# A change to a kernel

A Trainium2 kernel in Tile. Each change is traced through the code before it is run; then its result is given, and at the end why.

## The inputs

From the reference program:

~~~python
D_MODEL = 1024
BATCH = 1
SEQ = 512
DEPTH = 2
DEC_BATCH = 1
DEC_SEQ = 1024
PAST_LEN = 128
N_MIXERS = 2
N_A_LAYERS = (DEPTH + 1) // 2
N_B_LAYERS = DEPTH // 2
A_HEADS = 8
A_Q_LORA = 384
A_KV_LORA = 256
A_NOPE = 128
A_ROPE = 64
A_V = 128
A_WIDTH = A_HEADS * A_V
A_IN = A_Q_LORA + A_KV_LORA + A_ROPE + A_WIDTH
ROPE_THETA = 10000.0
Q_BLOCK = 128
B_WIDTH = 2 * D_MODEL
B_GROUPS = 8
B_GROUP_DIM = B_WIDTH // B_GROUPS
B_CHUNK = 128
B_IN = 3 * B_WIDTH
RMS_EPS = 1e-6
LN_EPS = 1e-5
kernel_name = "hybrid_mla_gmlp_encoder"
_first_inputs = setup_inputs
_narrow_inputs = setup_inputs
~~~

The reference program's inputs, by name, type and shape:

~~~text
x_prompt: float32 [1, 512, 1024]
x_sample: float32 [1, 1024, 1024]
norm_g: float32 [2, 1024]
final_g: float32 [1024]
a_w_in: float32 [1, 1024, 1728]
a_q_norm: float32 [1, 384]
a_kv_norm: float32 [1, 256]
a_w_q_up: float32 [1, 384, 1536]
a_w_kv_up: float32 [1, 256, 2048]
a_w_out: float32 [1, 1024, 1024]
b_w_in: float32 [1, 1024, 6144]
b_ln_g: float32 [1, 2048]
b_ln_b: float32 [1, 2048]
b_w_s: float32 [1, 8, 128, 128]
b_b_s: float32 [1, 8, 128]
b_w_out: float32 [1, 2048, 1024]
~~~

## The kernel

This version passes the check below. Parts that the changes do not touch are left out, as marked.

~~~python
from contextlib import ExitStack
import numpy as np
import concourse.bass as bass
import concourse.tile as tile
from concourse import mybir
from concourse.masks import make_identity
F32 = mybir.dt.float32
F32R = mybir.dt.float32r
AF = mybir.ActivationFunctionType
ALU = mybir.AluOpType
AX = mybir.AxisListType
D = 1024
KD = D // 128
# ... lines 14 to 18 left out
C = 512
V_NG0, V_NG1, V_FG, V_QG, V_KVG, V_LG, V_LB = 0, 8, 16, 24, 27, 29, 45
N_VEC = 61
H = 384
LEFT = ("A11", "A12", "S2", "S1", "S3", "S4", "A22")
BANK = "XYXZXZX"
PV = 28
class Weights:
# ... lines 27 to 32 left out
    def _load(self, i):
# ... lines 34 to 38 left out
        t = self.pool.tile([128, 1024], F32, tag="w_raw", bufs=3, name="w_raw")
# ... lines 40 to 42 left out
    def _split(self, i):
        made = self.made.pop(i, None)
        raw, n = made(*self.raw.pop(i, ())) if made else self.raw.pop(i)
        hi = self.pool.tile([128, 1024], F32R, tag="w_hi", bufs=3, name="w_hi")
        lo = self.pool.tile([128, 1024], F32R, tag="w_lo", bufs=3, name="w_lo")
        self.nc.scalar.copy(hi[:, :n], raw[:, :n])
# ... lines 49 to 69 left out
def trunk_kernel(tc, A):
# ... lines 71 to 74 left out
    def open_pool(name, side="left", **kw):
        es_p = ExitStack()
        p = es_p.enter_context(tc.tile_pool(
            name=name, bufs=1, side=side, reuse_waits="tile", **kw))
        opened[name] = es_p
        return p
    def close_pool(name):
        opened.pop(name).close()
    srcs = {}
    for i in range(14):
        srcs["wa", i] = A["wa"][i]
# ... lines 86 to 90 left out
    for G in range(2):
# ... lines 92 to 100 left out
    def step(fn, *keys):
        prog.append((keys, fn))
    st = {}
    def mm_tile(name="mm"):
        return st["ps"].tile([128, C], F32, tag=st["mm"], bufs=4, name=name)
    def big_tile(name="big"):
        return st["ps"].tile([128, 2 * C], F32, tag="big", bufs=2, name=name)
    def tmp(name="tmp", dtype=F32):
        return st["tp"].tile([128, C], dtype, tag="tmp", bufs=5, name=name)
# ... lines 110 to 115 left out
    def split(hi, lo, src):
        act.copy(hi, src)
# ... lines 118 to 122 left out
    def token_pow(ms, n_feat, eps, n=4):
        dve.tensor_scalar(out=ms[:, :n], in0=ms[:, :n], scalar1=1.0 / n_feat, scalar2=eps,
                          op0=ALU.mult, op1=ALU.add)
        r = st["tp"].tile([128, 4], F32, tag="rstd", bufs=4, name="rstd")
        pool_e.tensor_tensor(out=r[:, :n], in0=ms[:, :n], in1=st["mhalf"][:, :n], op=ALU.pow)
        return r
    def ms_tile():
        return st["tp"].tile([128, 4], F32, tag="ms", bufs=2, name="ms")
    def split_tmp(src):
        t = tmp("sh", F32R), tmp("sl", F32R)
# ... lines 133 to 135 left out
        ps = mm_tile("ps_n")
# ... lines 137 to 139 left out
    def norm_r(parts, n_feat, eps=RMS_EPS):
        ps = ones_mm(parts)
        dg = tmp("dg")
# ... lines 143 to 146 left out
    def norm_d(r):
        dg = tmp("dg")
# ... lines 149 to 152 left out
        ps = mm_tile("ps_st")
# ... lines 154 to 159 left out
        ps = mm_tile("ps_bc")
# ... lines 161 to 164 left out
    def sq_acc(acc, src, first, on_dve=False):
        if first:
            s = acc
        elif st["acc_n"] == 4:
            s = st["ap"].tile([128, C], F32, tag="sq", bufs=2, name="sq")
        else:
            s = tmp("sq")
# ... lines 172 to 177 left out
    def vec(i):
        return st["vec"][:, i:i + 1]
    def new_acc():
        return st["ap"].tile([128, C], F32, tag="acc", bufs=st["acc_n"], name="acc")
    def setup():
        st["W"] = Weights(nc, open_pool("w", side="right"), srcs, order, 1, 3)
        st["ps"], st["mm"] = open_pool("psum", space=bass.MemoryType.PSUM), "mm"
        const = open_pool("const")
        st["tp"] = open_pool("tmp")
        st["dram"] = open_pool("dram", space=bass.MemoryType.DRAM)
        st["ident"] = const.tile([128, 128], F32, name="ident")
        make_identity(nc, st["ident"])
        ones = tmp("ones")
        dve.memset(ones[:, :128], 1.0)
        st["onesr"] = const.tile([128, 128], F32R, name="onesr")
        act.copy(st["onesr"], ones[:, :128])
# ... lines 194 to 198 left out
        st["vec"] = const.tile([128, N_VEC], F32, name="vec")
        nc.sync.dma_start(out=st["vec"], in_=A["vec"])
        st["const"] = const
        act.copy(st["mhalf"], st["mhalf"])
        for g in range(3):
            for k in range(KD):
                st["x1d", g, k] = st["dram"].tile([128, C], F32, name=f"x1_{g}_{k}")
# ... lines 206 to 208 left out
    def ksl(k):
        return slice(k * 128, (k + 1) * 128)
    class AIn:
        def __init__(self, b, n_ch):
            self.b, self.n_ch = b, n_ch
        def open_in(self, side):
            st["ip", self.b] = st["ap"] = open_pool("in" + self.b, side=side)
# ... lines 216 to 218 left out
        def load_split(self, k, c, sq_on_dve=False):
            b, ip = self.b, st["ip", self.b]
            acc = st["acc", b, c]
            x = tmp("x")
            nc.sync.dma_start(out=x, in_=xsrc(b, k, c))
            hi = ip.tile([128, C], F32R, name=f"h_hi{k}_{c}")
            lo = ip.tile([128, C], F32R, name=f"h_lo{k}_{c}")
            act.activation(out=hi, in_=x, func=AF.Copy, scale=vec(V_NG0 + k))
            dve.scalar_tensor_tensor(
                out=lo, in0=x, scalar=vec(V_NG0 + k), in1=hi.bitcast(F32),
# ... lines 229 to 231 left out
        def stats0(self, c):
            st["n0", self.b, c] = split_tmp(st.pop(("acc", self.b, c)))
        def stats1(self, c):
            if self.b == "s":
                st["r0", self.b, c] = rstd_of(st.pop(("acc", self.b, c)), D)
            else:
                r = norm_r(st.pop(("n0", self.b, c)), D)
                st["n1", self.b, c] = norm_d(r)
        def stats2(self, c):
            if self.b == "s":
                bc = bcast_rstd(st.pop(("r0", self.b, c)))
            else:
                bc = ones_mm(st.pop(("n1", self.b, c)))
            t = st["ip", self.b].tile([128, C], F32, name=f"rbc{c}")
            act.copy(t, bc)
            st["rbc", self.b, c] = t
        def mm(self, f, c):
            wh, wl = st["W"].get(("wa", f))
            ps = mm_tile()
            mm3(ps, [(wh[:, ksl(k)], wl[:, ksl(k)], *st["h", self.b, k, c]) for k in range(KD)])
            st["aps", self.b, f, c] = ps
        def evac(self, f, c):
            b, n_ch = self.b, self.n_ch
            ps = st.pop(("aps", b, f, c))
            rbc = st["rbc", b, c]
            cc = slice(c * C, (c + 1) * C)
            if f < 5:
                if c == 0:
                    st["raw", b, f] = st["gp", b].tile(
                        [128, n_ch * C], F32, tag="g", bufs=8, name="raw")
                raw = st["raw", b, f][:, cc]
                dve.tensor_tensor(out=raw, in0=ps, in1=rbc, op=ALU.mult)
# ... lines 264 to 267 left out
            elif f == 5:
                kr = tmp("kr")
                dve.tensor_tensor(out=kr, in0=ps, in1=rbc, op=ALU.mult)
                cos, sin = tmp("cos"), tmp("sin")
                nc.sync.dma_start(out=cos, in_=A["cos"][:, cc])
                nc.sync.dma_start(out=sin, in_=A["sin"][:, cc])
                u = tmp("rope")
# ... lines 275 to 284 left out
            else:
                if c == 0:
                    st["gate", b, f - 6] = st["gp", b].tile(
                        [128, n_ch * C], F32, tag="g", bufs=8, name="gate")
                t = tmp("gt")
                dve.tensor_tensor(out=t, in0=ps, in1=rbc, op=ALU.mult)
                act.activation(out=st["gate", b, f - 6][:, cc], in_=t, func=AF.Silu)
        def lat0(self, kv, c):
            st["l0", self.b, kv, c] = split_tmp(st.pop(("lacc", self.b, bool(kv), c)))
        def lat1(self, kv, c):
            n = 256 if kv else 384
            if self.b == "s":
                st["l1", self.b, kv, c] = rstd_of(st.pop(("lacc", self.b, bool(kv), c)), n)
            else:
                st["l1", self.b, kv, c] = norm_d(norm_r(st.pop(("l0", self.b, kv, c)), n))
        def lat2(self, kv, c):
            b = self.b
            bc = (bcast_rstd if b == "s" else ones_mm)(st.pop(("l1", b, kv, c)))
            cc = slice(c * C, (c + 1) * C)
            for f in (3, 4) if kv else (0, 1, 2):
                raw = st["raw", b, f][:, cc]
                dve.scalar_tensor_tensor(out=raw, in0=raw, scalar=vec(V_QG + f), in1=bc,
# ... lines 307 to 312 left out
    def a_in_s():
        a = AIn("s", 2)
        def begin():
            st["gp", "s"] = open_pool("gates", side="right")
            st["lp", "s"] = open_pool("lats", side="right")
            st["krp", "s"] = open_pool("krs")
            a.open_in("left")
            W = st["W"]
            st["w0"] = [[W.pool.tile([128, 1024], F32R, tag="w_" + x, bufs=3, name="w0" + x)
                         for x in ("hi", "lo")] for _ in range(3)]
# ... lines 323 to 333 left out
        def k_step(k, c):
            def fn():
                if c == 0:
                    raw = st["W"].pool.tile([128, 384], F32, tag="w_raw", bufs=3, name="w0raw")
                    nc.sync.dma_start(out=raw, in_=A["wa0"][k])
                a.load_split(k, c, sq_on_dve=(c == 0))
                if c == 0:
                    for f in range(3):
                        split(st["w0"][f][0][:, ksl(k)], st["w0"][f][1][:, ksl(k)], raw[:, ksl(f)])
                if c == 1 and k == 0:
                    t = [big_tile(), big_tile()]
                    for f in range(3):
                        st["aps", "s", f, 1] = t[f // 2][:, (f % 2) * C:(f % 2 + 1) * C]
                if c == 0 or k < 4:
                    for f in range(3):
                        mm_part(f, c, [k])
                elif k == 7:
                    for f in range(3):
                        mm_part(f, c, range(4, 8))
            return fn
        for k in range(KD):
            step(k_step(k, 0))
        for k in range(KD):
# ... lines 357 to 375 left out
        for f in range(3, 14):
            for c in range(2):
                step(lambda f=f, c=c: a.mm(f, c), ("wa", f))
# ... lines 379 to 382 left out
        step(lambda: close_pool("ins"))
    def a_in_p(first):
        a = AIn("p", 1)
        def begin():
            close_pool("lats")
            a.open_in("right")
        prep = [begin] + [lambda k=k: a.load_split(k, 0) for k in range(KD)]
        prep.append(lambda: a.stats0(0))
        def begin2():
            close_pool("krs")
            st["gp", "p"] = open_pool("gatep")
            st["lp", "p"] = st["krp", "p"] = open_pool("latp")
# ... lines 395 to 403 left out
        steps = []
        for f in range(14):
            if f == 12:
                steps += first
            steps.append((lambda f=f: a.mm(f, 0), ("wa", f)))
            steps += [(e,) for e in extra.get(f, [])]
            if f >= 2:
                steps.append((lambda f=f: a.evac(f, 0),))
        return prep, steps
    def attention(b, n_ch):
# ... lines 414 to 416 left out
        def begin():
            ap = st["at", b] = open_pool("att" + b)
# ... lines 419 to 421 left out
        def p_k(h, c):
            def fn():
                wh, wl = st["W"].get(("wh", h))
                ps = mm_tile()
                cc = slice(c * C, (c + 1) * C)
                mm3(ps, [(wh[:, ksl(3 + k)], wl[:, ksl(3 + k)],
                          st["lat", b, 3 + k][0][:, cc], st["lat", b, 3 + k][1][:, cc])
                         for k in range(2)])
                if c == 0:
                    st["k", h] = [st["at", b].tile([128, T], F32R, tag="k" + x, bufs=2, name="k" + x)
                                  for x in "hl"]
                split(st["k", h][0][:, cc], st["k", h][1][:, cc], ps)
            return fn, ("wh", h)
        def p_q(h, c):
            def fn():
                wh, wl = st["W"].get(("wh", h))
                ps = mm_tile()
                cc = slice(c * C, (c + 1) * C)
                mm3(ps, [(wh[:, ksl(k)], wl[:, ksl(k)],
                          st["lat", b, k][0][:, cc], st["lat", b, k][1][:, cc])
                         for k in range(3)])
                st["q", h, c] = [st["at", b].tile([128, C], F32R, tag="q" + x, bufs=2, name="q" + x)
                                 for x in "hl"]
                split(st["q", h, c][0], st["q", h, c][1], ps)
            return fn, ("wh", h)
        def p_qr(p, c):
            cc = slice(c * C, (c + 1) * C)
            def f1():
# ... lines 450 to 454 left out
                qx, qs = st["qx"], st["qs"] = tmp("qx"), tmp("qs")
                act.copy(qx, ps)
# ... lines 457 to 463 left out
            def f3():
                qr = st["qx"]
                dve.tensor_tensor(out=qr, in0=qr, in1=st["qs"], op=ALU.add)
                for e in range(2):
                    t = st["at", b].tile([128, C], F32R, tag="qr", bufs=2 + n_ch, name="qr")
                    s, o = 64 * e, 64 * (1 - e)
                    act.copy(t[s:s + 64], qr[s:s + 64])
# ... lines 471 to 474 left out
        def p_v(p, i):
            def fn():
                wh, wl = st["W"].get(("wp", p))
                ps = mm_tile()
                for e in range(2):
                    tt = ksl(2 * i + e)
                    mm3(ps[:, e * 256:(e + 1) * 256],
                        [(st["lat", b, 3 + k][0][:, tt], st["lat", b, 3 + k][1][:, tt],
                          wh[:, 384 + k * 256:640 + k * 256], wl[:, 384 + k * 256:640 + k * 256])
                         for k in range(2)])
                t = [st["at", b].tile([128, 2, 256], F32R, tag=f"v{x}{i}", bufs=1, name="v" + x)
                     for x in "hl"]
                split(t[0].rearrange("p a b -> p (a b)"), t[1].rearrange("p a b -> p (a b)"), ps)
                st["v", p, i] = t
            return fn, ("wp", p)
        def scores(i):
# ... lines 491 to 493 left out
            for j2 in range(2):
# ... lines 495 to 497 left out
                cc = slice(kc * C, (kc + 1) * C)
# ... lines 499 to 506 left out
        def softmax1(i):
            s = st["s", i]
            sm = st["at", b].tile([128, 4, ns], F32, tag="sm", bufs=4, name="sm")
# ... lines 510 to 513 left out
            pt = st["at", b].tile([128, ns, T], F32, tag="p", bufs=2, name="p")
# ... lines 515 to 524 left out
        def transp(i):
            pt = st.pop(("p", i))[0].rearrange("p a b -> p (a b)")
            out = []
            for hf in range(2):
                ps = mm_tile("pst")
                for j in range(4):
                    pe.transpose(ps[:, ksl(j)], pt[:, ksl(hf * 4 + j)], st["ident"])
                out.append(ps)
            st["pst", i] = out
        def transp_evac(i):
            for j2, ps in enumerate(st.pop(("pst", i))):
                hf, e = (j2, i % 2) if n_ch == 2 else (0, j2)
                if e == 0:
                    st["pt", hf] = [st["at", b].tile([128, 4, 256], F32R, tag=f"pt{x}{hf}", bufs=1,
                                                     name="pt" + x) for x in "hl"]
                hi, lo = (t[:, :, ksl(e)] for t in st["pt", hf])
                split(hi, lo, ps.rearrange("p (a b) -> p a b", a=4))
        def pv(ci):
# ... lines 543 to 545 left out
            mm3(ps, [(st["v", h // 2, kt // 2][0][:, kt % 2, oh],
                      st["v", h // 2, kt // 2][1][:, kt % 2, oh],
                      st["pt", kt // 4][0][:, kt % 4, :], st["pt", kt // 4][1][:, kt % 4, :])
                     for kt in range(4 * n_ch)])
# ... lines 550 to 588 left out
        def main(weave, filler):
# ... lines 590 to 592 left out
            for i in range(n + 2):
                pc = pieces.get(i, [])
                if i >= n and filler:
                    step(*filler.pop(0))
# ... lines 597 to 625 left out
            step(lambda: close_pool("att" + b))
        return first, main
    class AOut:
        def __init__(self, b, n_ch, g0):
            self.b, self.n_ch, self.g0 = b, n_ch, g0
        def split_go(self, h, c):
            t = [st["go_pool"].tile([128, C], F32R, name=f"go{x}{h}") for x in "hl"]
            cc = slice(c * C, (c + 1) * C)
            split(t[0], t[1], st["gate", self.b, h][:, cc])
            st["go", self.b, h, c] = t
        def out(self, f, c):
            g = self.g0 + c
            x = tmp("x")
# ... lines 639 to 641 left out
            mm3(ps, [(wh[:, ksl(k)], wl[:, ksl(k)], *st["go", self.b, k, c]) for k in range(KD)])
# ... lines 643 to 647 left out
        def stats0(self, c):
            g = self.g0 + c
            st["n1", g] = split_tmp(st.pop(("acc1", g)))
        def stats(self, c):
            g = self.g0 + c
            r = norm_r(st.pop(("n1", g)), D)
            pool_e.tensor_copy(st["r1"][:, 4 * g:4 * g + 4], r)
    def b_setup():
        bp = st["b2"] = open_pool("b2", side="right")
# ... lines 657 to 660 left out
        st["h2a"] = open_pool("h2a", side="right")
        st["hq"] = open_pool("hq", side="right")
    def b_dram():
        dp = st["dram"]
        for vu in range(2):
            st["Sv", vu] = dp.tile([128, 4, 4, C], F32, name=f"sv{vu}")
        for i in range(16):
            st["Su", i] = dp.tile([128, 4, C], F32, name=f"su{i}")
        for k in range(KD):
            st["yd", k] = dp.tile([128, C], F32, name=f"yd{k}")
        for G in range(2):
            st["v2d", G] = dp.tile([128, 6, 2048], F32, name=f"v2d{G}")
            for d in range(16):
                st["sd", G, d] = dp.tile([128, 2 * H], F32, name=f"sd{G}_{d}")
    def b_bias(i):
        def fn():
            rs = mm_tile("rs")
            ones = tmp("ones")[:, :128]
            dve.memset(ones, 1.0)
            pe.matmul(rs, ones, st["wsT"][:, i * 4:(i + 1) * 4, :].rearrange("p a b -> p (a b)"),
                      start=True, stop=True)
            bs = tmp("bs")
            nc.sync.dma_start(out=bs, in_=A["bs"][:, i * C:(i + 1) * C].to_broadcast([128, C]))
            for j in range(8):
                d = 8 * i + j
                o = ksl(j // 2)
                dve.scalar_tensor_tensor(out=st["R"][:, d, :], in0=rs[:, o], scalar=vec(V_LB + d),
                                         in1=bs[:, o], op0=ALU.mult, op1=ALU.add)
        return fn
    def sums(o, x11, x12, x21, x22):
        for r, a, b, op in ((1, x21, x22, ALU.add), (0, o[1], x11, ALU.subtract),
# ... lines 692 to 707 stand in the diff
        vu, j = divmod(2 * n, PV)
        i, kt = divmod(j, 4)
        s, blk = AT[LEFT[i]]
        t = st["Sv", vu] if s else A["wv"][vu]
        return t[:, blk, kt:kt + 2, :].rearrange("p a b -> p (a b)")
    def bv_parts(G, q):
        hi, lo = st["W"].get(("bv", G, q // 2))
        o = slice(q % 2 * C, q % 2 * C + C)
        return hi[:, o], lo[:, o]
    def bu_src(G, n, j):
# ... lines 718 to 724 left out
        def m1(t, _):
            x = st["a", n, 1] = t
            o = [st["ws"].tile([128, 1024], F32, tag="su", bufs=4, name="su") for _ in range(2)]
            p = [t[:, h * C:(h + 1) * C] for t in o for h in range(2)]
            y = st.pop(("a", n, 0))
# ... lines 730 to 736 left out
        if j == 2:
            return None, lambda: (st.pop(("su", n)), 1024)
        return None, lambda: (st.pop(("a", n, 1))[:, C:], C)
# ... lines 740 to 742 left out
    def bu_parts(G, n, i):
        o = slice(PLACE[i][1] * C, PLACE[i][1] * C + C)
        return [t[:, o] for t in st["W"].get(bu_key(G, n, i))]
    def b_prep(G):
        Q = {}
        def load():
            for k in range(4):
                Q[k] = st["hq"].tile([128, 4, H], F32, name=f"hQ{k}")
                for j in range(2):
                    t0, t1 = 2 * H * G, 2 * H * (G + 1)
                    while t0 < t1:
                        g, o = divmod(t0, C)
                        h, q = divmod(t0 - 2 * H * G, H)
                        n = min(C - o, H - q, t1 - t0)
                        nc.sync.dma_start(out=Q[k][:, j + 2 * h, q:q + n],
                                          in_=st["x1d", g, k + 4 * j][:, o:o + n])
                        t0 += n
        def rb0(h):
            def fn():
                dg = tmp("dg")[:, :H]
                r = st["r1"][:, 6 * G + 3 * h:6 * G + 3 * h + 3]
                dve.tensor_tensor(out=dg.rearrange("p (a b) -> p a b", a=3),
                                  in0=st["ident"].unsqueeze(1).to_broadcast([128, 3, 128]),
                                  in1=r.unsqueeze(2).to_broadcast([128, 3, 128]), op=ALU.mult)
                t = tmp("sh", F32R), tmp("sl", F32R)
                split(t[0][:, :H], t[1][:, :H], dg)
                st["n2", h] = t
            return fn
        def rb1(h):
            def fn():
                a, b = st.pop(("n2", h))
                ps = mm_tile("ps_n")
# ... lines 775 to 782 stand in the diff
            hl = [t[:, j * H:(j + n) * H].rearrange("p (a b) -> p a b", a=n) for t in st[dst, k]]
            split(hl[0], hl[1], src)
        def first(k):
            def fn():
                q = Q[k]
# ... lines 788 to 794 stand in the diff
                split_to(k, "ga", 0, q[:, 0:2, :])
            return fn
        def second(k):
            def fn():
                q = Q[k]
                dve.tensor_tensor(out=q[:, 2, :], in0=q[:, 3, :], in1=q[:, 2, :], op=ALU.subtract)
                dve.tensor_tensor(out=q[:, 0, :], in0=q[:, 2, :], in1=q[:, 0, :], op=ALU.add)
                split_to(k, "ga", 2, q[:, 0:1, :])
            return fn
        def third(k):
            def fn():
                q = Q[k]
                x = tmp("t1")[:, :H].unsqueeze(1)
                dve.tensor_tensor(out=x, in0=q[:, 3:4, :], in1=q[:, 0:1, :], op=ALU.subtract)
                split_to(k, "ga", 3, x)
            return fn
        def fourth(k):
            def fn():
                q = Q[k]
                st["gb", k] = [st["h2b"].tile([128, 3 * H], F32R, tag=f"gb{e}{k}", bufs=1, name="gb" + e)
                               for e in "hl"]
                split_to(k, "gb", 0, q[:, 2:4, :])
            return fn
        def fifth(k):
            def fn():
                q = Q[k]
                dve.tensor_tensor(out=q[:, 1, :], in0=q[:, 1, :], in1=q[:, 0, :], op=ALU.subtract)
                split_to(k, "gb", 2, q[:, 1:2, :])
            return fn
        return [load] + [rb0(0), rb0(1), rb1(0), rb1(1)], [
            [f(k) for k in range(4)] for f in (first, second, third, fourth, fifth)]
    def right(i, k, o=slice(0, H)):
        t, j = (st["ga", k], i) if i < 4 else (st["gb", k], i - 4)
        return [a[:, j * H + o.start:j * H + o.stop] for a in t]
    def bank(role):
        return st["ps"].tile([128, C], F32, tag="x" if role == "X" else "y", bufs=4, name=role)
    def chain3(ps, lhs, rhs, first, last):
        (lh, ll), (rh, rl) = lhs, rhs
        pe.matmul(ps, lh, rh, start=first, stop=False, skip_group_check=True)
        pe.matmul(ps, lh, rl, start=False, stop=False, skip_group_check=True)
        pe.matmul(ps, ll, rh, start=False, stop=last, skip_group_check=True)
    def gather(i, ps, keep, new, n, sink):
        X, Y, Z = (ps.get(r) for r in "XYZ")
        def held(src):
            t = new("t")[:, :n]
            act.copy(t, src[:, :n])
# ... lines 841 to 843 left out
        elif i == 1:
            sink(0, 0, keep.pop("t1"), Y[:, :n])
# ... lines 846 to 849 left out
        elif i == 4:
            sink(1, 1, keep.pop("t5"), X[:, :n])
        elif i == 5:
            sink(0, 1, keep.pop("t2"), Z[:, :n])
        else:
            sink(1, 0, None, X[:, :n])
    def b_v(G):
        out = []
        for vu in range(2):
            banks = [{} for _ in range(3)]
            keeps = [{} for _ in range(3)]
            def sink_of(j, vu=vu):
                def sink(fi, th, held, ps):
                    tt, fc = 3 * th + j, 2 * vu + fi
                    if ("bn", tt) not in st:
                        st["bn", tt] = st["pv"].tile([128, 4, 6], F32, tag=f"bn{tt}", bufs=1, name="bn")
                    c = st["pv"].tile([128, C], F32, tag="c", bufs=5, name="c")
# ... lines 867 to 869 left out
                    act.activation(out=c, in_=ps, func=AF.Gelu)
                    dve.bn_stats(out=st["bn", tt][:, fc, :], in_=c)
                    nc.sync.dma_start(out=st["v2d", G][:, tt, fc * C:(fc + 1) * C], in_=c)
                return sink
            def new(_):
                return st["pv"].tile([128, C], F32, tag="t", bufs=4, name="t")
            for i in range(7):
                for k in range(4):
                    q = vu * PV + 4 * i + k
                    def fn(i=i, k=k, q=q, banks=banks, keeps=keeps, sink_of=sink_of, new=new):
                        w = bv_parts(G, q)
                        for j in range(3):
                            if k == 0 and i in (0, 1, 3):
                                banks[j][BANK[i]] = bank(BANK[i])
                            chain3(banks[j][BANK[i]], right(i, k, ksl(j)), w,
                                   k == 0 and i in (0, 1, 3), k == 3)
                        if k == 3:
                            for j in range(3):
                                gather(i, banks[j], keeps[j], new, C, sink_of(j))
                    out.append((fn, ("bv", G, q // 2)))
        def norm():
            mv = st["mv"]
            for tt in range(6):
                dve.bn_aggr(out=mv[:, tt, 0:2], in_=st.pop(("bn", tt)).rearrange("p a b -> p (a b)"))
            dve.tensor_scalar(out=mv[:, :6, 2], in0=mv[:, :6, 1], scalar1=LN_EPS, scalar2=None, op0=ALU.add)
            pool_e.tensor_tensor(out=mv[:, :6, 3], in0=mv[:, :6, 2], in1=st["mhalf"], op=ALU.pow)
        out.append((norm,))
# ... lines 897 to 909 stand in the diff
        def unit(n, func, outs, woven=()):
            banks, keep = {}, {}
            def sink(fi, th, held, ps):
                o = outs[fi]
                part = o[:, th * H:(th + 1) * H]
                if held is not None:
                    dve.tensor_tensor(out=part, in0=ps, in1=held, op=ALU.add)
                    if (fi, th) == (0, 1):
                        act.activation(out=o, in_=o, func=func)
                    elif fi:
                        act.activation(out=part, in_=part, func=func)
                else:
                    act.activation(out=part, in_=ps, func=func)
            for i in range(7):
                def fn(i=i):
                    wh, wl = bu_parts(G, n, i)
                    if i == 0:
                        for _ in range(2):
                            outs.append(st["pu"].tile([128, 2 * H], F32, tag="uo", bufs=6, name="uo"))
                    if i in (0, 1, 3):
                        banks[BANK[i]] = bank(BANK[i])
                    for k in range(4):
                        chain3(banks[BANK[i]][:, :H], (wh[:, ksl(k)], wl[:, ksl(k)]), right(i, k),
                               k == 0 and i in (0, 1, 3), k == 3)
# ... lines 934 to 940 stand in the diff
            def fn():
                d = 2 * p + e
                sv = st.pop("sv0", None) or new_sv()
                for h in range(2):
                    ps = bank("sv")
                    for j in range(3):
                        pe.matmul(ps[:, ksl(j)], st["vin", p][:, 3 * h + j, ksl(e)], st["wsT"][:, p, :],
                                  start=True, stop=True)
                    dve.scalar_tensor_tensor(
                        out=sv[:, h * H:(h + 1) * H].rearrange("p (a b) -> p a b", a=3),
                        in0=ps[:, :H].rearrange("p (a b) -> p a b", a=3),
                        scalar=vec(V_LG + d),
                        in1=st["R"][:, d:d + 1, :].to_broadcast([128, 3, 128]),
                        op0=ALU.mult, op1=ALU.add)
                dve.tensor_tensor(out=u[e], in0=sv, in1=u[e], op=ALU.mult)
            return fn
        def end(p, u, g):
            def fn():
                for e in range(2):
# ... lines 960 to 975 stand in the diff
            x = tmp("s")
            t0 = g * C
            while t0 < (g + 1) * C:
                G, o = divmod(t0, 2 * H)
                n = min(2 * H - o, (g + 1) * C - t0)
# ... lines 981 to 987 stand in the diff
        return fn
    def b_out(g, extra, last):
        HC = C // 2
        ys = {}
        def fin0():
            st["f0"] = split_tmp(st.pop(("acc2", g)))
        def fin1():
            st["fr"] = norm_d(norm_r(st.pop("f0"), D))
        def fin2():
            bc = ones_mm(st.pop("fr"))
            if g == 0:
                st["bc0"] = st["hq"].tile([128, C], F32, name="bc0")
                act.copy(st["bc0"], bc)
# ... lines 1001 to 1008 stand in the diff
        def scale_out(bc, o):
            for f in range(KD):
                y = ys[f // 4][:, f % 4, o]
                dve.scalar_tensor_tensor(out=y, in0=y, scalar=vec(V_FG + f), in1=bc,
                                         op0=ALU.mult, op1=ALU.mult)
                nc.sync.dma_start(out=A["y"][f][:, g * C + o.start:g * C + o.stop], in_=y)
        def half_norm(hf, sq):
            ps = mm_tile("ps_st")
            for j in range(2):
                js = ksl(2 * hf + j)
# ... lines 1019 to 1024 left out
        def half_scale(hf):
            r = st.pop("hr")
            ps = mm_tile("ps_bc")
            for j in range(2):
                pe.matmul(ps[:, ksl(j)], r[:, j:j + 1].to_broadcast([128, 128]),
                          st["ident"], start=True, stop=True)
            scale_out(ps[:, :HC], slice(hf * HC, hf * HC + HC))
        def out(f, u, key, o):
            n = o.stop - o.start
# ... lines 1034 to 1039 stand in the diff
            for kk in range(KD):
                k = 8 * u + kk
                sh, sl = (t[:, o] for t in st["sf", g, k])
                pe.matmul(ps, wh[:, ksl(kk)], sh, start=(k == 0), stop=False)
                pe.matmul(ps, wh[:, ksl(kk)], sl, start=False, stop=False)
                pe.matmul(ps, wl[:, ksl(kk)], sh, start=False, stop=(k == 15))
            if u == 1:
                if g == 0:
                    y = tmp("y")
                elif f // 4 not in ys:
                    ys[f // 4] = st["po"].tile([128, 4, C], F32, tag="y", bufs=4, name="y")
# ... lines 1051 to 1055 left out
                if n == C:
                    sq_acc(st["acc2", g], y, f == 0)
                    if g == 0:
                        nc.sync.dma_start(out=st["yd", f], in_=y)
                    return
                sq = tmp("sq")[:, :n]
                act.activation(out=sq, in_=y, func=AF.Square)
                hf = o.start // HC
                if (f, hf) in ((6, 0), (7, 1)):
                    a = st["acc2", g][:, o]
                    pool_e.tensor_tensor(out=a, in0=a, in1=sq, op=ALU.add)
                else:
                    st["hsq"] = sq
        todo = [(f, "wbo", slice(0, C)) for f in range(KD)]
        if last:
# ... lines 1071 to 1077 stand in the diff
                if i == 8:
                    step((lambda: half_norm(0, st["hsq"])) if u == 0 else lambda: half_scale(0))
                for e in extra[:1]:
                    step(e)
                extra = extra[1:]
# ... lines 1083 to 1089 stand in the diff
    a_in_s()
    first_s, main_s = attention("s", 2)
    first_p, main_p = attention("p", 1)
    steps(first_s)
# ... lines 1094 to 1100 stand in the diff
        st["go_pool"] = st["ap"] = open_pool("outs0", side="right")
        st["acc_n"] = 2
    step(open_out0)
    weave = [(2 + i, lambda i=i: out_s.split_go(i, 0)) for i in range(KD)]
    main_p(weave, [(lambda f=f: out_s.out(f, 0), ("wao", f)) for f in range(2)])
    def open_out1():
# ... lines 1107 to 1115 stand in the diff
    for f in range(KD):
# ... lines 1117 to 1125 stand in the diff
                step(lambda: st.update(go_pool=st["op"]))
# ... lines 1127 to 1133 stand in the diff
    def open_prep():
        close_pool("outs0")
        close_pool("gates")
        b_setup()
        st["ap"], st["acc_n"] = st["hq"], 1
    step(open_prep)
    head, kinds = b_prep(0)
    rest = sum(kinds[1:], [])
    woven = [[lambda: out_s.stats(1), head[0]], head[1:3], head[3:5]] + [[f] for f in kinds[0]] + [rest[:2]]
    for f in range(KD):
        step(lambda f=f: out_p.out(f, 0), ("wao", f))
# ... lines 1145 to 1147 left out
    def open_b():
        close_pool("outp")
        close_pool("gatep")
        close_pool("psum")
        st["ps"], st["mm"] = open_pool("psumb", space=bass.MemoryType.PSUM), "y"
    def open_in():
        st["pre"] = open_pool("pre")
        st["h2b"] = open_pool("h2b")
        st["pv"] = open_pool("pv")
    def open_ug(G):
        close_pool("pv")
        st["pu"] = open_pool("pu")
    def open_su(G):
        close_pool("hq")
        if G == 0:
            st["ws"] = open_pool("ws", side="right")
    def open_out(G):
        close_pool("pu")
        close_pool("h2b")
        if G == 0:
            close_pool("ws")
            st["hq"] = open_pool("hq", side="right")
        else:
            close_pool("h2a")
            close_pool("b2")
        st["po"] = open_pool("po")
        st["ap"], st["acc_n"] = st["po"] if G else st["hq"], 1 + G
    def close_out():
# ... lines 1176 to 1182 stand in the diff
            step(*s)
            if rest:
                step(rest.pop(0))
            if i in late:
                step(late[i])
# ... lines 1188 to 1206 stand in the diff
        for k in keys:
            pass
    seq, live = [], []
    inst = {}
    prog2 = []
    for keys, fn in prog:
        ks = []
        for k in keys:
            if k not in live:
                live.append(k)
                if len(live) > 4:
                    live.pop(0)
# ... lines 1219 to 1225 left out
    for keys, fn in prog2:
# ... lines 1227 to 1234 left out
    for name in list(opened)[::-1]:
        close_pool(name)
# ... lines 1237 to 1243 left out
def _layout(I):
# ... lines 1245 to 1249 left out
    A["xs"] = I["x_sample"][0].T.reshape(KD, 128, TS)
    A["xp"] = I["x_prompt"][0].T.reshape(KD, 128, TP)
# ... lines 1252 to 1255 left out
    A["wa"] = np.stack([flat(kp(wi[:, f * 128:(f + 1) * 128])) for f in range(14)])
# ... lines 1257 to 1279 left out
    A["vec"] = np.concatenate([v.reshape(-1, 128).T for v in (
# ... lines 1281 to 1284 left out
def kernel(**inputs):
# ... lines 1286 to 1291 left out
    A["y"] = nc.dram_tensor("y", (KD, 128, TS + TP), F32, kind="ExternalOutput").ap()
# ... lines 1293 to 1297 left out
~~~

## The check

Each version is built for the chip and then run in the instruction-level simulator with its race detector on. The run must end, and the outputs must be finite and agree with the reference within bounds. A version can fail by a data race, a semaphore race, a deadlock, NaN or inf, wrong values, a read of memory that it has not written, or a refusal by the build. The simulator fills memory that was never written with NaN and refuses most reads of bytes that still belong to an earlier tile. Tile gives a tile its slot at its first write; tiles of one tag take their slots in the order in which the code first writes them, while other ready work may be reordered; a deadlock over slots is found when the kernel is built.

## Change 1, to the kernel above

~~~diff
--- before.py
+++ after.py
@@ -692,16 +692,18 @@
                             (2, x11, x21, ALU.subtract), (3, x12, o[0], ALU.subtract)):
             dve.tensor_tensor(out=o[r], in0=a, in1=b, op=op)
     def w_sums(u):
-        def fn():
-            vu, kt, hf = u // 8, u // 2 % 4, u % 2
-            o = slice(hf * 256, hf * 256 + 256)
-            t = st["ws"].tile([128, 4, 256], F32, tag="ws", bufs=2, name="ws")
+        vu, kt, hf = u // 8, u // 2 % 4, u % 2
+        o = slice(hf * 256, hf * 256 + 256)
+        def load():
+            t = st["wsum", u] = st["ws"].tile([128, 4, 256], F32, tag="ws", bufs=3 - vu, name="ws")
             nc.sync.dma_start(out=t, in_=A["wv"][vu][:, :, kt, o])
+        def make():
+            t = st.pop(("wsum", u))
             for r, a, b, op in ((3, 2, 3, ALU.add), (2, 0, 2, ALU.subtract),
                                 (0, 3, 0, ALU.subtract), (1, 1, 0, ALU.subtract)):
                 dve.tensor_tensor(out=t[:, r, :], in0=t[:, a, :], in1=t[:, b, :], op=op)
             nc.sync.dma_start(out=st["Sv", vu][:, :, kt, o], in_=t)
-        return fn
+        return load, make
     AT = {"A11": (0, 0), "A12": (0, 1), "A22": (0, 3),
           "S2": (1, 0), "S4": (1, 1), "S3": (1, 2), "S1": (1, 3)}
     def bv_src(n):
@@ -775,8 +777,8 @@
                 pe.matmul(ps[:, :H], st["onesr"], a[:, :H], start=True, stop=False)
                 pe.matmul(ps[:, :H], st["onesr"], b[:, :H], start=False, stop=True)
                 if h == 0:
-                    st["rbc1"] = st["hq"].tile([128, 2, H], F32, name="rbc")
-                act.copy(st["rbc1"][:, h, :], ps[:, :H])
+                    st["rbc1", G] = st["pre" if G else "hq"].tile([128, 2, H], F32, name="rbc")
+                act.copy(st["rbc1", G][:, h, :], ps[:, :H])
             return fn
         def split_to(k, dst, j, src):
             n = src.shape[1]
@@ -788,7 +790,7 @@
                 for j in range(2):
                     dve.scalar_tensor_tensor(
                         out=q[:, j:j + 3:2, :], in0=q[:, j:j + 3:2, :],
-                        scalar=vec(V_NG1 + k + 4 * j), in1=st["rbc1"],
+                        scalar=vec(V_NG1 + k + 4 * j), in1=st["rbc1", G],
                         op0=ALU.mult, op1=ALU.mult)
                 st["ga", k] = [st["h2a"].tile([128, 4 * H], F32R, tag=f"ga{e}{k}", bufs=1, name="ga" + e)
                                for e in "hl"]
@@ -897,13 +899,14 @@
         return out
     def b_ug(G, early):
         def load_v(p):
+            v = st["vin", p] = st["pu"].tile([128, 6, 256], F32, tag="vin", bufs=2, name="vin")
+            nc.sync.dma_start(out=v, in_=st["v2d", G][:, :, p * 256:(p + 1) * 256])
+        def norm_v(p):
             def fn():
-                v = st["pu"].tile([128, 6, 256], F32, tag="vin", bufs=2, name="vin")
-                nc.sync.dma_start(out=v, in_=st["v2d", G][:, :, p * 256:(p + 1) * 256])
+                v = st["vin", p]
                 for tt in range(6):
                     dve.tensor_scalar(out=v[:, tt, :], in0=v[:, tt, :], scalar1=st["mv"][:, tt, 0:1],
                                       scalar2=st["mv"][:, tt, 3:4], op0=ALU.subtract, op1=ALU.mult)
-                st["vin", p] = v
             return fn
         def new(_):
             return st["pu"].tile([128, H], F32, tag="t", bufs=4, name="t")
@@ -934,7 +937,8 @@
                     gather(i, banks, keep, new, H, sink)
                 step(fn, bu_key(G, n, i))
                 for s in woven[i:i + 1]:
-                    step(s)
+                    if s:
+                        step(s)
         def new_sv():
             return st["pu"].tile([128, 2 * H], F32, tag="sv", bufs=2, name="sv")
         def mix(p, u, e):
@@ -960,16 +964,15 @@
                     dve.tensor_tensor(out=u[e], in0=u[e], in1=g[e], op=ALU.mult)
                     nc.sync.dma_start(out=st["sd", G, 2 * p + e], in_=u[e])
             return fn
-        step(load_v(0))
-        step(lambda: st.update(sv0=new_sv()))
+        step(lambda: (load_v(0), st.update(sv0=new_sv())))
         for p in range(8):
             u, g = [], []
-            unit(2 * p, AF.Gelu, u)
+            unit(2 * p, AF.Gelu, u, ((), (), norm_v(0)) if p == 0 else ())
             if p < 7:
-                step(load_v(p + 1))
+                step(lambda p=p: load_v(p + 1))
             for e in range(2):
                 step(mix(p, u, e))
-            unit(2 * p + 1, AF.Silu, g, early if p == 7 else ())
+            unit(2 * p + 1, AF.Silu, g, early if p == 7 else ((), (), norm_v(p + 1)))
             step(end(p, u, g))
     def s_load(g, d, pre=0):
         def fn():
@@ -981,7 +984,7 @@
                 nc.sync.dma_start(out=x[:, t0 - g * C:t0 - g * C + n], in_=st["sd", G, d][:, o:o + n])
                 t0 += n
             hl = [st["pre"].tile([128, C], F32R, name=f"s{e}{d}") if d < pre else
-                  st["po"].tile([128, C], F32R, tag="s" + e, bufs=24 if g else 15, name="s" + e)
+                  st["po"].tile([128, C], F32R, tag="s" + e, bufs=24 if g else 16, name="s" + e)
                   for e in "hl"]
             split(hl[0], hl[1], x)
             st["sf", g, d] = hl
@@ -1001,8 +1004,10 @@
             else:
                 scale_out(bc, slice(0, C))
         def fin3(f):
-            y = tmp("y")
-            nc.sync.dma_start(out=y, in_=st["yd", f])
+            st["yl", f] = tmp("y")
+            nc.sync.dma_start(out=st["yl", f], in_=st["yd", f])
+        def fin4(f):
+            y = st["yl", f]
             dve.scalar_tensor_tensor(out=y, in0=y, scalar=vec(V_FG + f), in1=st["bc0"],
                                      op0=ALU.mult, op1=ALU.mult)
             nc.sync.dma_start(out=A["y"][f][:, :C], in_=y)
@@ -1034,6 +1039,7 @@
             wh, wl = st["W"].get(key)
             if u == 0:
                 st["ops", f] = mm_tile()
+            else:
                 st["xr", f] = tmp("xr")
                 nc.sync.dma_start(out=st["xr", f][:, :n], in_=st["x1d", g, f][:, o])
             ps = st["ops", f][:, :n]
@@ -1071,7 +1077,7 @@
             lo, hi = slice(0, HC), slice(HC, C)
             todo[6:] = [(6, "wbo", lo), (7, "wbo", lo), (7, "wbo", hi), (6, "wbo2", hi)]
         todo = [(i, *t, u) for i, t in enumerate(todo) for u in range(2)]
-        todo[1], todo[2] = todo[2], todo[1]
+        todo[:6] = todo[0:6:2] + todo[1:6:2]
         for i, f, nm, o, u in todo:
                 key = (nm, f, u)
                 step(lambda a=(f, u, key, o): out(*a), key)
@@ -1083,7 +1089,7 @@
         if last:
             step(lambda: half_norm(1, st["hsq"]))
             step(lambda: half_scale(1))
-        return [fin0, fin1, fin2] + [lambda f=f: fin3(f) for f in range(KD if g == 0 else 0)]
+        return [fin0, fin1, fin2], [[lambda f=f, fn=fn: fn(f) for f in range(KD)] for fn in (fin3, fin4)]
     def steps(lst):
         for s in lst:
             step(*s)
@@ -1094,7 +1100,26 @@
     prep_p, mm_p = a_in_p(first_p)
     weave = [(57 + (0 if i == 0 else min(1 + (i - 1) * 6 // 8, 7)), f) for i, f in enumerate(prep_p)]
     main_s(weave, [mm_p[0], mm_p[2]])
-    steps(mm_p[1:2] + mm_p[3:])
+    def open_sums():
+        if ("v2d", 0) not in st:
+            b_dram()
+        st["ws"] = open_pool("ws", side="right")
+    def sums_at(n, us):
+        if 0 <= n - 2 < len(us):
+            step(w_sums_of[us[n - 2]][1])
+        if 0 <= n < len(us):
+            step(w_sums_of[us[n]][0])
+    w_sums_of = [w_sums(u) for u in range(16)]
+    n = 0
+    for s in mm_p[1:2] + mm_p[3:]:
+        step(*s)
+        if len(s) > 1 and s[1][0] == "wa":
+            if n == 0:
+                step(open_sums)
+            sums_at(n, range(8))
+            if n == 9:
+                step(lambda: close_pool("ws"))
+            n += 1
     out_s, out_p = AOut("s", 2, 0), AOut("p", 1, 2)
     def open_out0():
         close_pool("inp")
@@ -1107,9 +1132,7 @@
         close_pool("latp")
         st["op"] = open_pool("outp")
         st["go_pool"] = open_pool("outs1")
-        st["ws"] = open_pool("ws")
-        b_dram()
-    sums_v = [w_sums(u) for u in range(16)]
+        open_sums()
     step(open_out1)
     for h in range(KD):
         step(lambda h=h: out_s.split_go(h, 1))
@@ -1117,9 +1140,9 @@
         for c in range(2):
             if f > 1 or c:
                 step(lambda f=f, c=c: out_s.out(f, c), ("wao", f))
-                for _ in range(2 if f in (3, 4) and c else 1):
-                    if sums_v:
-                        step(sums_v.pop(0))
+                sums_at(2 * f + c - 3, range(8, 16))
+                if 2 * f + c == 13:
+                    step(lambda: close_pool("ws"))
             if f == 7:
                 step(lambda: out_s.stats0(0)) if c == 0 else step(lambda: out_s.stats(0))
             if f == 2 and c == 0:
@@ -1127,7 +1150,6 @@
             if f > 1 and c or f > 5:
                 step(lambda i=(f - 2 if c else f): out_p.split_go(i, 0))
     def end_out_s():
-        close_pool("ws")
         close_pool("outs1")
     step(end_out_s)
     step(lambda: out_s.stats0(1))
@@ -1176,7 +1198,9 @@
         close_pool("po")
         close_pool("pre")
     step(open_b)
-    late = {1: lambda: out_p.stats0(0), 5: lambda: out_p.stats(0), 33: b_bias(0), 37: b_bias(1)}
+    head, kinds = b_prep(1)
+    late = {1: lambda: out_p.stats0(0), 5: lambda: out_p.stats(0), 33: b_bias(0), 37: b_bias(1),
+            41: lambda: (head[1](), head[2]()), 45: lambda: (head[3](), head[4]())}
     for G in range(2):
         step(open_in)
         for i, s in enumerate(b_v(G)):
@@ -1188,19 +1212,23 @@
             if i == 30:
                 step(lambda G=G: open_su(G))
         step(lambda G=G: open_ug(G))
-        npre = (1, 3)[G]
+        npre = (0, 3)[G]
         b_ug(G, [s_load(G, d, npre) for d in range(npre)])
         step(lambda G=G: open_out(G))
-        for d in range(npre, 16):
+        for d in range(npre, 8):
             step(s_load(G, d, npre))
+        tail = [lambda i=i, G=G: [s_load(G, d)() for d in range(i, i + 4)] for i in (8, 12)]
         if G == 0:
-            head, kinds = b_prep(1)
-            fin = b_out(0, [lambda: (head[0](), head[1](), head[2]())] + head[3:] + sum(kinds[:3], []), False)
+            fin, yio = b_out(0, tail + head[:1] + sum(kinds[:3], []), False)
             rest = sum(kinds[3:], [])
             step(close_out)
             late = {2 + 2 * i: f for i, f in enumerate(fin)}
+            for f in range(KD):
+                late[7 + 2 * f] = yio[0][f]
+                late[12 + 2 * f] = yio[1][f]
         else:
-            fin = b_out(1, [s_load(2, d) for d in range(16)], False)
+            pair = [lambda i=i: [s_load(2, d)() for d in (i, i + 1)] for i in (0, 2)]
+            fin, _ = b_out(1, tail + pair + [s_load(2, d) for d in range(4, 16)], False)
             b_out(2, fin, True)
     order = []
     for keys, _ in prog:
~~~

### Trace

1. The hunks, in order.
- `w_sums`: split into `load` and `make`; tag "ws" in pool `st["ws"]` goes from `bufs=2` to `bufs=3 - vu`; the tile is passed as `st["wsum", u]`.
- `rb1`: `rbc1` keyed by G, in pool "hq" for G=0 and "pre" for G=1, shape [128, 2, 384].
- `first`: reads `st["rbc1", G]`.
- `b_ug`: `load_v` only loads, `norm_v` normalises; tag "vin", bufs 2.
- `unit`: skips empty woven entries.
- `b_ug` body: `norm_v` woven at i=2 of a unit.
- `s_load`: tags "sh"/"sl" in "po", 15 to 16 slots for g=0.
- `fin3`/`fin4`: load of `yd` into a `tmp` tile, then scale and store; tag "tmp", bufs 5.
- `out`: `xr` load moves from u=0 to u=1.
- `todo[:6]` reordered; PSUM tag "y", bufs 4.
- `b_out` returns two lists.
- `open_sums`, `sums_at`: sums 0..7 woven into `mm_p`, pool "ws" on the right side.
- `open_out1` calls `open_sums`; sums 8..15 woven; "ws" closed at `2 * f + c == 13`.
- `end_out_s` no longer closes "ws".
- `b_prep(1)` called before the G loop; `late` 41 and 45.
- G loop: `npre=(0,3)`, `tail`, `pair`, `late` entries for `yio`.

2. First sums. Are there ten "wa" steps, so that every make runs before the close? `mm_p` holds 14 mm steps; `mm_p[0]` is mm(0). If `extra` has nothing at f=0, `mm_p[1]` is mm(1), and `mm_p[2]` is mm(2) or an extra. At least 12 remain, so n reaches 9. n=0: open, load 0. n=2: make 0, load 2. n=7: make 5, load 7. n=9: make 7, close. At most tiles n-1 and n are open after load n, with 3 slots. All eight have vu=0, so `bufs` is 3 throughout. "inp" is open beneath on the right and is closed only in `open_out0`, after "ws". `b_dram` runs once under the `("v2d", 0)` test, before make 0 uses `st["Sv", 0]`.

3. Second sums. `2 * f + c - 3` runs from -2 (f=0, c=1) and 0 (f=1, c=1) upward by one to 12. n=0 loads u=8; n=2 makes 8 before loading 10, which frees the slot with `bufs=2`; n=9 makes 15; the close is at n=10. On the right, "outs0" lies beneath and closes later in `open_prep`. On the left "outs1" is again on top at `end_out_s`. Space: one round takes 3 × 4 KiB, the other 2 × 4 KiB moved to the right; the total cannot be formed from the printed lines.

4. `rbc1` for G=1. `late[41]` runs `rb0(0)`, `rb0(1)` inside `b_v(0)`. They read `st["r1"]` columns 6..8 and 9..11. Columns 4..7 come from `out_s.stats(1)`, columns 8..11 from `late[5]`, `out_p.stats(0)`. Both come earlier. They take dg, sh, sl twice: six `tmp` tiles, but each dg is released after its split, so four stay held until `late[45]`, within five. Between i=41 and 45 `b_v` uses only "pv" tiles and `b_bias(1)` ended at 37. `rb1` takes `mm_tile` on tag "y". At i=45, vu=1, i=4, k=1: the three Z banks hold "y" slots, the Y banks were last used at i=2 of the schedule, so the fourth slot serves `ps_n` twice. The tile goes in "pre" of G=0, which closes at `close_out`, after `kinds[0]` (`first`), its only reader. Closed by that order.

5. Does the `b_out(0)` weave fit? `tail` 2 + `head[:1]` 1 + 12 kinds = 15 extras over 16 steps. Order: (0,0), (1,0), (2,0), (0,1), (1,1), (2,1), (3,0)... The tails run after steps 0 and 1, so `sf[0, 8..15]` exists at step 3. Sixteen "sh" and sixteen "sl" tiles match `bufs=16`. Three `ops` banks stay open, four slots. `head[0]` writes Q in the reopened "hq" after step 2, `first(0)` follows step 3. With keys (0,0),(1,0),(2,0),(0,1), each key is used once. The `W.get` lines are left out.

6. g=1 and g=2 on 24 slots. g=1, d=0..2 go to "pre"; d=3..15 take 13 slots. Extras: 2 tails, 2 pairs, 12 singles = 16. g=2 tiles d=0..10 fill the 24; d=10 is extra 10, after step 10. d=11 follows step 11 and needs a g=1 tile released. `sf[1, 3]` is last read at step 14, (7,0). So the `split` for d=11 waits for the step 14 matmuls. Compare the old order: 16 singles, d=11 also after step 11. The position is identical, 4 + (11 - 4) = 11. Does the moved `xr` create a cycle? The `tmp("s")` tiles for d=11, 12, 13 stay held until step 14. Step 13 needs `xr`, plus what `sq_acc` takes with `acc_n`=2: one `sq`. That is 5 at most, and step 14 needs no `tmp` tile now. Step 14 needs a "y" bank and weights for (7,0); the banks of f=4, 5 are evacuated by steps 9 and 11. The weight split uses ScalarE and VectorE, as does the blocked split; the scheduler may issue other ready work, and the weight tags are separate. The `tmp` pressure before step 14 is no higher than before, when `xr` was held across u=0 as well.

7. `late` for G=1. fin0..2 sit at 2, 4, 6; loads at 7, 9, ..., 21 (odd); scales at 12, 14, ..., 26 (even). No key collides. Is tag "tmp" enough? fin1 leaves two tiles (`fr`), freed by fin2 at 6. Loads: i=7 y0, 9 y1, 11 y2, 12 scale 0 and store, 13 y3, 14 scale 1, 21 y7, 26 scale 7. Three or four live. Do others take `tmp` here? `rest` is `fourth` and `fifth`, which take none. `bc0` is in "hq", written at 6, last read at 26, and `open_su` closes "hq" at 30. `yd[f]` was written in `out` for g=0. The rule that tiles are first written in code order gives y5 after y4, with y0 long released.

8. `b_ug`. `(load_v(0), st.update(sv0=new_sv()))` runs inside the step. `norm_v(0)` runs at i=2 of unit 0, before mix(0); `mv` was written by `norm` in `b_v`. p=0: load 1 in the second slot, mix 0, `norm_v(1)` in unit 1. p=1: load 2 waits for vin 0, released after mix 0. p=6: load 7, `norm_v(7)` in unit 13. p=7 uses `early`, `[]` for G=0. Each v is normalised once. `step(lambda p=p: load_v(p + 1))` binds p.

9. Closures and `xr`. `tail` binds G; `s_load(G, d)()` has pre=0, correct for d≥8. `out` at u=1 loads `xr` before the omitted lines 1051 to 1055, which are left out; `ops[f]` is set at u=0. With `last`, todo has 20 steps, and the reorder touches only f=0..2; fin0..2 follow steps 0..2, with three `ops` banks open and one "y" slot left. fin1 takes `ps_n` and `ps_st` tiles in turn, each released after its read, and fin2 `bc` is released by `scale_out`. The `ys` tag has 4 slots: two for g=1, two for g=2.

10. Weighing. No certain fault was found. The open risks are SBUF space (12 KiB "ws" beside "inp", 4 KiB more in "po", `rbc` 3 KiB in "pre" against two 2 KiB tiles removed) and a slot deadlock on "y" or "tmp". The riskiest new access is the read of `st["rbc1", 1]` from "pre", closed by `close_out` coming after `kinds[0]`. The forecast is a pass.

Verdict before the run: it passes the check (chance of passing: 66 in 100).

### Result

The version passed the check. It also gave the right result on a Trainium2 chip.

## Why change 1 passed

A near version deadlocked:

~~~text
DeadlockException: Deadlock detected!
Tile sh_12121 (needed by I-12123, InstTensorCopy from kernel.py::117) is waiting for a slot of tag 'sh' (without tag= or offset=, a tile's tag is its name) of pool 'po' (bufs=15); all of that tag's slots are held by sh_11969, sh_11975, sh_11981, sh_11987, sh_11993, sh_11999, sh_12005, sh_12011, sh_12048, sh_12054, sh_12060, sh_12066, sh_12103, sh_12109, sh_12115.
Tile w_hi_12229 (needed by I-12231, InstTensorCopy from kernel.py::48) is waiting for a slot of tag 'w_hi' (without tag= or offset=, a tile's tag is its name) of pool 'w' (bufs=3); all of that tag's slots are held by w_hi_12072, w_hi_12127, w_hi_12186.
[cut]
~~~

From that version to this one:

~~~diff
--- before.py
+++ after.py
@@ -985,5 +985,5 @@
                 t0 += n
             hl = [st["pre"].tile([128, C], F32R, name=f"s{e}{d}") if d < pre else
-                  st["po"].tile([128, C], F32R, tag="s" + e, bufs=24 if g else 15, name="s" + e)
+                  st["po"].tile([128, C], F32R, tag="s" + e, bufs=24 if g else 16, name="s" + e)
                   for e in "hl"]
             split(hl[0], hl[1], x)
~~~

The tightest place was the slot count of tags "sh" and "sl" in pool "po" for g=0. The change sets `npre = (0, 3)[G]`, so for G=0 the test `d < pre` never holds and no split tile goes to "pre". The loop `for d in range(npre, 8)` makes eight tiles per tag and the two `tail` entries make eight more, sixteen in all.

Every f reads them again through `st["sf", g, k]` with `k = 8 * u + kk`. Tiles d=0..7 are last read at step (7,0), and d=8..15 at (7,1). The first u=1 step, (0,1), already reads d=15, and the later steps need the PSUM slots it frees. So all sixteen must be live together. The rule comes from the code and the message: a tag needs as many slots as tiles live at once. `bufs=24 if g else 16` meets that exactly.

The near version kept 15, enough only while `npre` was 1 and d=0 sat in "pre". Its message shows `sh_12121` waiting on tag 'sh' of pool 'po' (bufs=15) with fifteen holders listed, so it is the sixteenth, likely d=15. The `w_hi_12229` wait is likely a consequence, its three slots held for matmuls stuck behind that split. Tile found this while building, so no program resulted.

The trace in hindsight. Step 5 decided it: sixteen tiles per tag against `bufs=16`. Step 7 says "Three or four live"; the loads and scales give three at most in code order (y0..y2 at 11, y1..y3 at 13). Step 2 guessed at the left-out `extra`, but its count of at least 12 "wa" steps holds either way; steps 5, 6 and 9 rested on left-out `W.get`, `sq_acc` and `out` lines. Step 6 also guessed at the scheduler's handling of the blocked split. Step 4 says the Y banks were last used at i=2; `BANK = "XYXZXZX"` gives Y only to i=1 and the printed `gather` lines read it at `i == 1`, so its conclusion that a "y" slot is free for `ps_n` stands. Step 9 gives fin1 a `ps_st` tile; the printed lines do not show that tile inside `norm_r` or `norm_d`, since lines 149 to 152 are left out, and it likely belongs to `rstd_of`. The pass settles SBUF space and the slot doubts on "y" and "tmp".

To carry over. When a change alters how many tiles go to a side pool (here `npre`), recount the tiles left on the main tag that are live together, from first write to last read, against its `bufs`.
